# Transformer block: gated delta rule, Fourier and MLA branches, modulation, FFN

A Trainium2 kernel in Tile, and a series of changes to it. Each change is traced through the code, then its result is given.

The kernel normalises 256 latent and 256 context tokens, applies a scale and a shift computed from `c` and `c_ctx`, projects the result, runs three token-mixing branches, merges them with gates and ends in a feed-forward network. Most weight products split each fp32 operand into a high and a low F32R part, and `mm3` adds three matmuls into PSUM. The object `od` fixes the issue order under `tc.manual_schedule()`, interleaving a stream of PE jobs with generator chains, and Tile adds the semaphores and the slot waits. PSUM holds four rotating `acc` slots in `psa` and the tags `p0` to `p3` of `psb`, each with one slot. SBUF pools are opened and closed from both sides during the kernel, so later pools take over the bytes of closed ones.

## The inputs

The reference program's inputs, by name, type and shape:

~~~text
x: float32 [1, 256, 2048]
c: float32 [1, 2048]
ctx: float32 [1, 256, 2048]
c_ctx: float32 [2048]
w_ada: float32 [1, 2048, 12288]
b_ada: float32 [1, 12288]
norm_g: float32 [1, 4, 2048]
w_in: float32 [1, 2048, 12128]
dn_conv: float32 [1, 5, 3072]
dn_a_log: float32 [1, 2, 8]
dn_dt_bias: float32 [1, 2, 8]
dn_norm_g: float32 [1, 128]
mla_q_norm_g: float32 [1, 512]
mla_kv_norm_g: float32 [1, 256]
w_uq: float32 [1, 512, 1536]
w_ukv: float32 [1, 256, 2048]
w_branch: float32 [1, 3, 1024, 2048]
w_out: float32 [1, 2048, 2048]
w_ffn_in: float32 [1, 2048, 11264]
w_ffn_out: float32 [1, 5632, 2048]
~~~

## The kernel

This version passes the check below. Parts that the changes do not touch are left out, as marked.

~~~python
from contextlib import ExitStack
import numpy as np
import concourse.bass as bass
import concourse.tile as tile
from concourse import mybir
from concourse._compat import with_exitstack
F32 = mybir.dt.float32
F32R = mybir.dt.float32r
AF = mybir.ActivationFunctionType
ALU = mybir.AluOpType
AX = mybir.AxisListType
P = 128
D = 2048
KT = D // P
TL = 256
TC = 256
EPS = 1e-6
NH = 8
FF = 5632
NF = FF // P
Q0, K0, V0, Z0, B0, CQ0, CKV0, KR0, U0, G0 = 0, 1024, 2048, 3072, 4096, 4128, 4640, 4896, 4960, 5984
MLA_SCALE = 192.0 ** -0.5
BIG = 1e30
SEQ = "v0 v1 b2 q0 q1 e0 z0 z1 g10 g11 g12 g13 g00 f0 u0 u1 g01 g02 g03 g20 g21 g22 g23"
COLS = {"b2": (B0 + 448, 416)}
COLS.update({f"{n}{s}": (c + s * 512, 512) for n, c in (("v", V0), ("q", Q0), ("z", Z0), ("u", U0)) for s in range(2)})
COLS.update({f"g{b}{s}": (G0 + b * D + s * 512, 512) for b in range(3) for s in range(4)})
KC = 2
WE = KC * 512
RAWB = 4
ARAWB = 2
XT = 4
SLACK = 100.0
DEP = 127.0
XLAT = 100.0
SCD = 5
FIND = 1.0
CK = 0.4
WB = 4
AHEAD = 2
BGI = 5000.0
BGI2 = 2700.0
BGI3 = 3000.0
LIM = 6000.0
def bcast_rows(ap, offset, n):
    return bass.AP(tensor=ap.tensor, offset=ap.offset + offset, ap=[[0, P], [1, n]])
def free_len(ap):
    n = 1
    for d in ap.shape[1:]:
        n *= d
    return n
class Event:
    def __init__(self, at=None):
        self.at = at
class Engine:
    def __init__(self, order, eng, cost):
        self.order, self.eng, self.cost, self.busy, self.last = order, eng, cost, 0.0, None
        self.marks = False
# ... lines 59 to 89 left out
    def now(self):
        return self.pe_t
# ... lines 92 to 102 left out
    def dve_cost(self, name, out, a, k):
        n = free_len(out) if name != "tensor_reduce" else free_len(k["in_"])
        src = k.get("in0", k.get("in_"))
        fast = name == "memset" or name in ("tensor_copy", "tensor_scalar") and src.space != bass.MemoryType.PSUM
        fixed = 130.0 if name in ("tensor_scalar", "scalar_tensor_tensor") else 65.0
        return fixed + n * (0.52 if fast else 6.4 if name == "reciprocal" else 1.04)
    def act_cost(self, name, out, a, k):
        if name != "activation":
            return 60.0
        scale = k.get("scale", a[4] if len(a) > 4 else 1.0)
        fixed = 60.0 if (a[1] if len(a) > 1 else k["in_"]).space == bass.MemoryType.PSUM else 90.0
        return fixed + free_len(out) * 0.833 + 95.0 * ("accum_out" in k) + 126.0 * (not isinstance(scale, float))
    def pool_cost(self, name, out, a, k):
        if name == "dma_start":
            return 1000.0
        n = free_len(out)
        return 500.0 + 165.0 * n if k.get("op") == ALU.pow else 100.0 + n * (2.2 if name == "tensor_tensor" else 1.3)
    def dma(self, out, in_):
        self.sync.dma_start(out=out, in_=in_)
        size = 4
        for d in out.shape:
            size *= d
        self.dma_busy = max(self.dma_busy, self.pe_t) + size / 360.0
        return Event(self.dma_busy + 2100.0)
    def add(self, gen, delay=0.0):
        done = Event()
        self.chains.append([max(self.pe_t, self.mark) + delay * 1000, gen, done])
        return done
    def fire(self, ev, delay=0.0):
        ev.at = max(self.pe_t, self.dve.busy, self.act.busy) + delay * 1000
    def ready(self, c):
        return c[0].at if isinstance(c[0], Event) else c[0]
# ... lines 135 to 142 left out
    def force(self, gen):
        self.step(next(c for c in self.chains if c[1] is gen))
# ... lines 145 to 168 left out
    def until(self, *evs):
        while any(e.at is None for e in evs):
            self.once()
    def drain(self):
        while self.cur is not None or self.jobs:
            self.once()
    def finish(self):
        while self.chains or self.cur is not None or self.jobs:
            self.once()
# ... lines 178 to 199 left out
def kernel_body(ctx, tc, x, c, ctx_in, c_ctx, w_ada, b_ada, norm_g, w_in, dn_conv, dn_a_log, dn_dt_bias,
# ... lines 201 to 217 left out
    const = ctx.enter_context(tc.tile_pool(name="const", bufs=1))
    wp = ctx.enter_context(tc.tile_pool(name="wp", bufs=WB))
    psa = ctx.enter_context(tc.tile_pool(name="psa", bufs=4, space=bass.MemoryType.PSUM))
    psb = ctx.enter_context(tc.tile_pool(name="psb", bufs=1, space=bass.MemoryType.PSUM))
    dram = ctx.enter_context(tc.tile_pool(name="dram", bufs=1, space=bass.MemoryType.DRAM))
    ctx.enter_context(tc.manual_schedule())
    def dump(name, ap):
        if name in dbg:
            nc.gpsimd.dma_start(out=dbg[name], in_=ap)
    def acc():
        return psa.tile([P, 512], F32, tag="acc", name="acc")
    def pst(i):
        return psb.tile([P, 512], F32, tag=f"p{i}", name=f"p{i}")
    def acopy(o, i, scale=1.0):
        act.activation(o, i, AF.Copy, bias=0.0, scale=scale)
    def vcopy(o, i):
        dve.tensor_copy(out=o, in_=i)
    def vmul(o, i, col):
        dve.tensor_scalar(out=o, in0=i, scalar1=col, scalar2=None, op0=ALU.mult)
    def amul(o, i, col):
        act.activation(o, i, AF.Copy, bias=0.0, scale=col)
    def split(hi, lo, src, eng=None):
        acopy(hi, src)
        (eng or dve).tensor_tensor(out=lo, in0=src, in1=hi.bitcast(F32), op=ALU.subtract)
    def wview(t, kt, n):
        return t[:, : kt * n].rearrange("p (a b) -> p a b", b=n)
    def mm3(o, ah, al, bh, bl, start, stop):
        pe.matmul(o, ah, bh, start=start, stop=False, skip_group_check=True)
        pe.matmul(o, ah, bl, start=False, stop=False, skip_group_check=True)
        pe.matmul(o, al, bh, start=False, stop=stop, skip_group_check=True)
    def mm3s(o, prods):
        for i, (ah, al, bh, bl) in enumerate(prods):
            mm3(o, ah, al, bh, bl, i == 0, i == len(prods) - 1)
    def transpose4(pt, src, n=4):
        for b in range(n):
            pe.transpose(pt[:, b * P : (b + 1) * P], src[:, b * P : (b + 1) * P], ident)
# ... lines 254 to 261 left out
    def load_to(i):
        while wptr[0] < min(i, len(tiles)):
            src, kt, n = tiles[wptr[0]]
            raw = wview(wp.tile([P, WE], F32, tag="raw", name="raw", bufs=RAWB), kt, n)
            raws[wptr[0]] = raw, od.dma(out=raw, in_=src)
            wptr[0] += 1
    def get(i, ahead=AHEAD):
        split_to(i + ahead + 1, i + 1)
        hi, lo, t = got.pop(i)
        od.pe_t = max(od.pe_t, t)
        return hi, lo
    def split_to(i, must=0, eng=None):
        while wptr[1] < min(i, len(tiles)):
# ... lines 275 to 281 left out
            hi = wview(wp.tile([P, WE], F32R, tag="hi", name="hi"), kt, n)
            lo = wview(wp.tile([P, WE], F32R, tag="lo", name="lo"), kt, n)
            split(hi, lo, raws.pop(j)[0], eng)
            got[j] = (hi, lo, max(act.busy, (eng or dve).busy))
            wptr[1] += 1
# ... lines 287 to 296 left out
    wb = {}
    for nm in SEQ.split():
        if nm in COLS:
            wb[nm] = reserve(w_in, 0, *COLS[nm], KT)
# ... lines 301 to 312 left out
    def g_fm(base, nk, xs, evac):
        nb = tiles[base][2] // P
        accs = [acc() for _ in range(nb)]
        for kk in range(nk):
# ... lines 317 to 319 left out
            for b in range(nb):
                bs = slice(b * P, (b + 1) * P)
                for i, (xh, xl) in enumerate(xs):
                    o = accs[b][:, i * 256 : (i + 1) * 256]
                    mm3(o, wh[:, k, bs], wl[:, k, bs], xh[:, kk, :], xl[:, kk, :], kk == 0 and i == 0, kk == nk - 1)
# ... lines 325 to 331 left out
    def g_tm(base, nk, n, toks, evac, kt=KC):
        accs = [acc() for _ in toks]
        for kk in range(nk):
            k = kk % kt
            if k == 0:
                wh, wl = get(base + kk // kt)
            for i, (xh, xl, ts) in enumerate(toks):
                mm3(accs[i][:, :n], xh[:, kk, ts], xl[:, kk, ts], wh[:, k, :], wl[:, k, :], kk == 0, kk == nk - 1)
                if kk == nk - 1:
# ... lines 341 to 346 left out
    def job(f, *a, **k):
        od.jobs.append(lambda: f(*a, **k))
    cs = const.tile([P, 9, P], F32, name="cs")
    ident, ones, tri_f, tri_b, m_strict, m_up, m_lo, _, rotm = (cs[:, i, :] for i in range(9))
    rp = const.tile([P, 2, 128], F32, name="rp")
    rpT = const.tile([P, 2, 256], F32, name="rpT")
    pc = const.tile([P, 96 + 70 + 120], F32, name="pc")
    bA = pc[:, 0:96]
    gB = pc[:, 96:166]
    cw = pc[:, 166:286]
    sc = const.tile([P, KT, 32], F32, name="sc")
    modT = const.tile([P, 6, KT, 2], F32, name="modT")
    dtb = const.tile([P, 16], F32, name="dtb")
    alog = const.tile([P, 16], F32, name="alog")
    dng = const.tile([P, P], F32, name="dng")
    nhalf = const.tile([P, 8], F32, name="nhalf")
    ba = const.tile([P, 4, 32], F32, name="ba")
    dg = const.tile([P, 8, 64], F32, name="dg")
    small = ctx.enter_context(tc.tile_pool(name="small", bufs=8))
    adap = ctx.enter_context(tc.tile_pool(name="adap", bufs=2))
    es_h2 = ExitStack()
    hl = es_h2.enter_context(tc.tile_pool(name="hl", bufs=1))
    xj_l = [hl.tile([P, 2, D], (F32, F32R)[i], tag=f"hl{i}", name=f"xl{i}") for i in range(2)]
    es_ml = ExitStack()
    ml = es_ml.enter_context(tc.tile_pool(name="ml", bufs=1, side="right"))
    cq = ml.tile([P, 2, 512], F32, name="cq")
    ckv = ml.tile([P, 4, 256], F32, name="ckv")
    kr = ml.tile([P, 4, 64], F32, name="kr")
    es_hc = ExitStack()
    hc = es_hc.enter_context(tc.tile_pool(name="hc", bufs=1, side="right", reuse_waits="tile"))
    xj_c = [hc.tile([P, 2, D], (F32, F32R)[i], tag=f"hc{i}", name=f"xc{i}") for i in range(2)]
    es_zp = ExitStack()
    zp = es_zp.enter_context(tc.tile_pool(name="zp", bufs=3, reuse_waits="tile"))
    es_tp = ExitStack()
    tp = es_tp.enter_context(tc.tile_pool(name="tp", bufs=1, side="right", reuse_waits="tile"))
    xnT = [tp.tile([P, KT, 256], F32, name=f"xnT{i}") for i in range(2)]
    def rstd_of(ss, n, scale):
        r = small.tile([P, 8], F32, tag="rstd", name="rstd")[:, :n]
        dve.tensor_scalar(out=r, in0=ss, scalar1=scale, scalar2=EPS, op0=ALU.mult, op1=ALU.add)
        pool.tensor_tensor(out=r, in0=r, in1=nhalf[:, :n], op=ALU.pow)
        return r
    def token_rstd(src, junk):
        ss = small.tile([P, 1], F32, tag="ss", name="ss")
        act.activation(junk, src, AF.Square, accum_out=ss)
        return rstd_of(ss, 1, 1.0 / src.shape[-1])
    tk = [slice(0, P), slice(P, 2 * P)]
    cc = small.tile([P, 2, KT], F32, tag="cc", name="cc", bufs=1)
    pl = cq.rearrange("p a (b c) -> p (a b) c", c=P)
    def load_tokens(w, src):
        for t in range(2):
            od.dma(out=w[0][:, t, :], in_=src[t * P : (t + 1) * P, :])
        return [(w[0][:, t, :], w[1][:, t, :]) for t in range(2)]
    x_l = load_tokens(xj_l, x)
    nc.scalar.dma_start(out=cc[:, 0, :], in_=c[0].rearrange("(p j) -> p j", j=KT))
    nc.scalar.dma_start(out=cc[:, 1, :], in_=c_ctx.rearrange("(p j) -> p j", j=KT))
    nc.scalar.dma_start(out=cs, in_=cst)
    nc.scalar.dma_start(out=pl[:96, 0, :], in_=b_ada[0].rearrange("(r p) -> r p", p=P))
    nc.scalar.dma_start(out=pl[:64, 1, :], in_=norm_g[0].rearrange("i (r p) -> (i r) p", p=P))
    nc.scalar.dma_start(out=pl[64:68, 1, :], in_=mla_q_norm_g[0].rearrange("(r p) -> r p", p=P))
    nc.scalar.dma_start(out=pl[68:70, 1, :], in_=mla_kv_norm_g[0].rearrange("(r p) -> r p", p=P))
    nc.scalar.dma_start(out=pl[:120, 2, :], in_=dn_conv[0].rearrange("t (r p) -> (t r) p", p=P))
    nc.gpsimd.dma_start(out=rp, in_=rope.rearrange("(t p) n -> p t n", p=P))
    nc.gpsimd.dma_start(out=rpT, in_=ropet)
    nc.gpsimd.dma_start(out=dtb, in_=bcast_rows(dn_dt_bias, 0, 16))
    nc.gpsimd.dma_start(out=alog, in_=bcast_rows(dn_a_log, 0, 16))
    nc.gpsimd.dma_start(out=dng, in_=bcast_rows(dn_norm_g, 0, P))
# ... lines 413 to 415 left out
    def load_a01():
        if alist:
            r, m, jc = alist.pop(0)
            if an[0] % (XT + ARAWB) < XT:
                w = tp.tile([P, 8, P], F32, tag="xt", name="xt", bufs=XT)
            else:
                w = wview(wp.tile([P, WE], F32, tag="araw", name="araw", bufs=ARAWB), 8, P)
            an[0] += 1
            c0 = m * D + r * P
            od.dma(out=w, in_=w_ada_v[:, jc : jc + 8, c0 : c0 + P])
            a01.append((m, jc, w))
# ... lines 427 to 432 left out
    dve.memset(nhalf, -0.5)
    dve.memset(sc, 0.0)
    act.activation(sc[:, :, 0:2].rearrange("p j t -> p t j"), cc, AF.Silu)
    for i, (n, o) in enumerate(((96, 0), (70, 96), (120, 166))):
        t = pst(2)
        pe.transpose(t[:, :n], pl[:n, i, :], ident[:n, :n])
        vcopy(pc[:, o : o + n], t[:, :n])
    def ada_mm(pa):
        m, jc, w = a01.pop(0)
        for j in range(8):
            q = 32 * (j % 4)
            pe.matmul(pa[q : q + 32, m * P : (m + 1) * P], sc[:, jc + j, :], w[:, j, :], start=m == 1 and jc + j < 4,
                      stop=jc + j >= KT - 4, skip_group_check=True)
        load_a01()
    def ada_ev(pa):
        ev = adap.tile([P, 256], F32, tag="aacc", name="ev")
        vcopy(ev, pa[:, 0:256])
        return ev
    def ada_fin(r, pa, ev):
        pt = pa[:, 256:512]
        transpose4(pt, ev, 2)
        v = modT[:, 0:2, r, :]
        dve.tensor_reduce(out=v, in_=pt.rearrange("p (m t c) -> p m c t", m=2, t=4)[:, :, 0:2, :], axis=AX.X,
                          op=ALU.add)
        dve.tensor_tensor(out=v, in0=v, op=ALU.add,
                          in1=bA[:, 0 : 2 * KT].rearrange("p (m k) -> p m k", m=2)[:, :, r : r + 1].to_broadcast([P, 2, 2]))
    def scale_cols(m, k0, n, g, w):
        v = modT[:, m, k0 : k0 + n, 0:w]
        gg = gB[:, g * KT + k0 : g * KT + k0 + n].unsqueeze(2).to_broadcast([P, n, w])
        dve.scalar_tensor_tensor(out=v, in0=v, scalar=1.0, in1=gg, op0=ALU.add, op1=ALU.mult)
    def modulate(xnT, dst, k, which):
        v = xnT[:, k, :]
        dve.tensor_scalar(out=v, in0=v, scalar1=modT[:, 1, k, which : which + 1],
                          scalar2=modT[:, 0, k, which : which + 1], op0=ALU.mult, op1=ALU.add)
        split(dst[0][:, k, :], dst[1][:, k, :], v)
    def norm_tokens(xts, dst):
        for xt, junk in xts:
            r = token_rstd(xt, junk)
            vmul(xt, xt, r)
        for t, (xt, _) in enumerate(xts):
            for j in range(4):
                pt = pst(2 + j % 2)
                transpose4(pt, xt[:, j * 512 : (j + 1) * 512])
                (vcopy if j % 2 else acopy)(dst[:, j * 4 : j * 4 + 4, tk[t]], pt.rearrange("p (b t) -> p b t", b=4))
            yield
    pa = pst(0)
    for _ in norm_tokens(x_l, xnT[1]):
        ada_mm(pa)
    for _ in range(2):
        ada_mm(pa)
    ada_fin(0, pa, ada_ev(pa))
    hTl = [hl.tile([P, KT, TL], F32R, tag=f"hl{i}", name=f"hTl{i}") for i in range(2)]
    scale_cols(1, 0, 1, 0, 2)
    modulate(xnT[1], hTl, 0, 0)
    startw = {}
    kacc = [acc() for _ in range(4)]
    def col_step(o2, wh, wl, kk, xs=(0, 1)):
        for i in xs:
            xh, xl = xcl[i]
            mm3(o2[:, i * 256 : (i + 1) * 256], wh, wl, xh[:, kk, :], xl[:, kk, :], kk == 0 and i == 1, kk == KT - 1)
    def weights(kk):
        if kk % KC == 0:
            startw["k"] = get(bk0[kk // KC], 1)
            startw["b"] = get(bb0[kk // KC], 1)
# ... lines 497 to 505 left out
    k0_step(0, xs=(1,))
    for _ in norm_tokens(x_c, xnT[0]):
        pass
    hTc = [hc.tile([P, KT, TC], F32R, tag=f"hc{i}", name=f"hTc{i}") for i in range(2)]
    xcl[0] = tuple(hTc)
    modulate(xnT[0], hTc, 0, 1)
    lat_toks = [(hTl[0], hTl[1], s) for s in tk]
    ctx_toks = [(hTc[0], hTc[1], s) for s in tk]
    xl_ = [tuple(hTl)]
    def apply_round(r):
        scale_cols(1, r, 1, 0, 2)
        modulate(xnT[0], hTc, r, 1)
        modulate(xnT[1], hTl, r, 0)
    al = [pst(2), pst(3)]
    def b0_step(kk):
        wh, wl = startw["b"]
        k = kk % KC
        for i, (xh, xl, ts) in enumerate(lat_toks + ctx_toks):
            o, n = (al[i][:, 0:448], 448) if i < 2 else (al[0][:, 448 + (i - 2) * 32 : 480 + (i - 2) * 32], 32)
            mm3(o, xh[:, kk, ts], xl[:, kk, ts], wh[:, k, :n], wl[:, k, :n], kk == 0 and i < 2, kk == KT - 1)
    xa = [zp.tile([P, 512], F32, tag="sg", name="xa") for _ in range(2)]
    xa += [ckv[:, 2 * i : 2 * i + 2, :].rearrange("p a b -> p (a b)") for i in range(2)]
    def x0_step(u):
# ... lines 529 to 532 left out
        for k in range(4):
            for i, (xh, xl) in enumerate(xcl):
                wh, wl = (v[:, k, b % 2 * P : (b % 2 + 1) * P] for v in startw["x"])
                mm3(o[:, i * 256 : (i + 1) * 256], wh, wl, xh[:, 4 * g + k, :], xl[:, 4 * g + k, :],
                    k == 0 and i == 0, k == 3)
        if g == 0:
            vcopy(xa[b], o)
        else:
            dve.tensor_tensor(out=xa[b], in0=o, in1=xa[b], op=ALU.add)
    for r in range(1, KT):
        pa = pst(0)
        for _ in range(4):
            ada_mm(pa)
        if r > 1:
            weights(r - 1)
        ev = ada_ev(pa)
        k0_step(r - 1, xs=(1, 0) if r > 1 else (0,))
        ada_fin(r, pa, ev)
        apply_round(r)
        b0_step(r - 1)
# ... lines 553 to 556 left out
    bd = es_bd.enter_context(tc.tile_pool(name="bd", bufs=1, reuse_waits="tile"))
    es_cv = ExitStack()
    cv = es_cv.enter_context(tc.tile_pool(name="cv", bufs=1, reuse_waits="tile"))
    qkvd = [dram.tile([P, 2048], F32, name=f"qkvd{h}") for h in range(NH)]
    yd = [dram.tile([P, NH, 256], F32, name=f"yd{i}") for i in range(2)]
    def conv_worker(b, a, blk, regions, kind, h):
# ... lines 563 to 568 left out
        if b < 4:
            ai = cv.tile([P, 512], F32, tag=f"ai{b}", name="ai", bufs=1)
# ... lines 571 to 573 left out
        def gen(q):
            o = cv.tile([P, 512], F32, tag=f"cvo{q}", name="cvo")
# ... lines 576 to 578 left out
            for t, os, is_ in ((0, (2, 256), (0, 254)), (1, (1, 256), (0, 255)), (3, (0, 255), (1, 256)),
# ... lines 580 to 585 left out
                if t == 1 or t == 4:
                    yield 0.0
            act.activation(o[:, :n], o[:, :n], AF.Silu)
            yield 0.4
            pt = pst(cvn[0] % 2)
            cvn[0] += 1
            transpose4(pt, o, nch)
            if kind == "v":
                kt = cv.tile([P, 512], F32, tag=f"kT{q}", name="vt")
# ... lines 595 to 598 left out
            junk = cv.tile([P, P], F32, tag="sqj", name="sqj")
            ss = small.tile([P, 4], F32, tag="ss4", name="ss4")
            for i in range(nch):
                act.activation(junk, pt[:, i * P : (i + 1) * P], AF.Square, accum_out=ss[:, i : i + 1])
            kt = cv.tile([P, 4, P], F32, tag=f"kt{q}", name="kt")
# ... lines 604 to 616 left out
            kT = cv.tile([P, 512], F32, tag=f"kT{q}", name="kT")
# ... lines 618 to 628 left out
        def f(b, a):
            i = strip * 4 + b % 4
            g = conv_worker(b, a, off + i, regions, kind, i)
            cvq.append(g)
# ... lines 633 to 661 left out
    def bg_load():
        if bgl and len(bgr) < ARAWB and not bgp[0]:
            src, fn = bgl.pop(0)
            raw = wview(wp.tile([P, WE], F32, tag="araw", name="araw", bufs=ARAWB), KC, 512)
            bgr.append((raw, fn, od.dma(out=raw, in_=src)))
# ... lines 667 to 677 left out
    def ada_bg(m, s):
        c0 = m * D + s * 512
        box = []
        def f(w):
            if not box:
                box.extend((adap.tile([P, 512], F32, tag="aacc", name="aacc"), 0))
            a, j = box
            wj, col = w[:, j % KC, :], sc[:, j, 0:1]
            if j == 0:
                vmul(a, wj, col)
            else:
                dve.scalar_tensor_tensor(out=a, in0=wj, scalar=col, in1=a, op0=ALU.mult, op1=ALU.add)
            box[1] = j + 1
            if j + 1 == KT:
                bgf[0] += 1
                od.add(fin_cols(m, s, a), FIND)
            return (j + 1) % KC == 0
# ... lines 695 to 716 left out
    rowd = {m: dram.tile([KT, P], F32, name=f"rowd{m}") for m in (2, 5)}
    def row_out(m):
# ... lines 719 to 721 left out
        g = small.tile([64, P], F32, tag="gcr", name="rowm", bufs=1)[:KT]
# ... lines 723 to 725 left out
    def load_rows(m, G):
        yield ada_in[m]
        od.dma(out=G, in_=bcast_rows(rowd[m], 0, D))
        yield
# ... lines 730 to 744 left out
    def mla_prep():
        for src in [cq[:, i, :] for i in range(2)] + [ckv[:, i, :] for i in range(4)]:
            r = token_rstd(src, zp.tile([P, 512], F32, tag="sg", name="nj")[:, : src.shape[-1]])
# ... lines 748 to 750 left out
        krs = zp.tile([P, 512], F32, tag="sg", name="krs")[:, 0:64]
# ... lines 752 to 759 left out
    gcd = dram.tile([64, P], F32, name="gcd")
    def nview(t):
        return t.rearrange("p (h d c) -> p h d c", h=NH, d=2)
    def decay():
        a_in = ba[:, :, 16:32].rearrange("p c (d h) -> p d c h", d=2)
        b_in = ba[:, :, 0:16].rearrange("p c (d h) -> p d c h", d=2)
        t2 = small.tile([P, 4, 16], F32, tag="g2", name="g2", bufs=1)
        t3 = small.tile([P, 4, 16], F32, tag="g3", name="g3", bufs=1)
# ... lines 768 to 779 left out
        for d in range(2):
            dve.scalar_tensor_tensor(out=nview(gg)[:, :, d, :].rearrange("p h c -> p c h"),
                                     in0=t2[:, :, d * 8 : d * 8 + 8], scalar=-1.0,
                                     in1=alog[:, d * 8 : d * 8 + 8].unsqueeze(1).to_broadcast([P, 4, 8]),
                                     op0=ALU.mult, op1=ALU.mult)
        yield 0.5
        pg = pst(2)
        pgv = pg[:, 0:64].rearrange("p (d h c) -> p d h c", d=2, h=NH)
        for d, tri in enumerate((tri_f, tri_b)):
            pe.matmul(pgv[:, d], tri, nview(gg)[:, :, d, :], start=True, stop=True, skip_group_check=True)
        pe.matmul(pg[:, 64:128], ones, gg, start=True, stop=True, skip_group_check=True)
        vcopy(nview(gc), pgv.rearrange("p d h c -> p h d c"))
        vcopy(tot, pg[:, 64:128])
        dve.tensor_tensor(out=kf, in0=tot, in1=gc, op=ALU.subtract)
        yield 0.5
# ... lines 795 to 797 left out
        pt = pst(3)
        pe.transpose(pt[:64, :P], gc, ident)
        gcr = small.tile([64, P], F32, tag="gcr", name="gcr", bufs=1)
        vcopy(gcr, pt[:64, :P])
        yield 1.5
        od.dma(out=gcd, in_=gcr)
        dve.scalar_tensor_tensor(out=nview(nb_)[:, :, 0, :], in0=nview(nb_)[:, :, 0, :], scalar=-1.0,
                                 in1=nview(be)[:, :, 0, :], op0=ALU.mult, op1=ALU.mult)
        vmul(nview(nb_)[:, :, 1, :], nview(nb_)[:, :, 1, :], -1.0)
        for d, op in enumerate((ALU.add, ALU.subtract)):
            v = nview(lb)[:, :, d, :]
            dve.tensor_tensor(out=v, in0=v, in1=nview(gc)[:, :, d, :], op=op)
    dec_done = od.add(decay(), 1.0)
    Ad = [dram.tile([P, 8, P], F32, name=f"Ad{h}") for h in range(NH)]
    Xd = [dram.tile([P, 2, 1024], F32, name=f"Xd{g}") for g in range(2)]
    def build_A(hs):
        def load(h):
            kT = bd.tile([P, 512], F32, tag=f"kTa{h % 2}", name="kTa")
            od.dma(out=kT, in_=qkvd[h][:, 0:512])
            gb = bd.tile([P, 8, P], F32, tag=f"gcB{h % 2}", name="gcB")
            return kT, gb, od.dma(out=gb, in_=bcast_rows(gcd, h * 1024, 1024).rearrange("p (n f) -> p n f", n=8))
        for h in hs:
            yield k_in[h]
            kT, gb, e = load(h)
            yield e
            for d, op in enumerate((ALU.subtract, ALU.add)):
                v = gb[:, d * 4 : d * 4 + 4, :]
                dve.tensor_tensor(out=v, in0=v, in1=m_strict.unsqueeze(1).to_broadcast([P, 4, P]), op=op)
# ... lines 826 to 841 left out
    def solve32(g):
        LX = bd.tile([P, 2, 32, 32], F32, tag="LX", name="LX")
        L, X = LX[:, 0], LX[:, 1]
        tm = bd.tile([P, 256], F32, tag="tm", name="tm")
# ... lines 846 to 855 left out
        for j in range(31):
# ... lines 857 to 861 left out
            if j % 2 == 1:
                yield 0.3
        vcopy(L, X.rearrange("p i j -> p j i"))
        yield 0.3
        od.dma(out=Xd[g][:, 0, :], in_=X.rearrange("p i j -> p (i j)"))
# ... lines 867 to 879 left out
    def ev_u(s):
        def f(i, a):
            if i == 0:
                us.append(ft.tile([P, 2, 512], F32, name=f"us{s}"))
            acopy(us[s][:, i, :], a)
            if i == 1:
                od.fire(u_in[s])
# ... lines 887 to 889 left out
    def fourier():
        csr = ft.tile([P, 2, 512], F32, name="csr")
        od.dma(out=csr, in_=dft.rearrange("(t p) n -> p t n", p=P))
        for g in range(4):
            if g % 2 == 0:
                yield u_in[g // 2]
            ph = ft.tile([P, 2, 512], F32, tag="ph", name="ph")
# ... lines 897 to 904 left out
            for cb in range(2):
# ... lines 906 to 910 left out
                yt = ft.tile([P, 256], F32, tag="yt", name="yt")
                vcopy(yt, a[:, :256])
                yield 0.2
                e = od.dma(out=yd[1][:, g * 2 + cb, :], in_=yt)
        yield e
        es_ft.close()
        yr1 = es_y1.enter_context(tc.tile_pool(name="yr1", bufs=1, reuse_waits="tile")).tile([P, NH, 256], F32, name="yr1")
        od.dma(out=yr1, in_=yd[1])
        bx["yr", 1] = [yr1[:, 0:4, :], yr1[:, 4:8, :]]
    def ev_z(strip):
        def f(i, a):
            s = zp.tile([P, 4, P], F32, tag="sg", name="zs")
            act.activation(s.rearrange("p h d -> p (h d)"), a, AF.Silu)
            dve.tensor_tensor(out=s, in0=s, in1=dng.unsqueeze(1).to_broadcast([P, 4, P]), op=ALU.mult)
            def spill():
                yield 0.3
                for h in range(4):
                    od.dma(out=qkvd[strip * 4 + h][:, 1792 + i * P : 1920 + i * P], in_=s[:, h, :])
                if strip == 1 and i == 1:
                    od.fire(z_done, 2.0)
            od.add(spill())
        return f
    sgd = [dram.tile([P, 2, D], F32, name=f"sgd{i}") for i in range(3)]
    spills = []
    def ev_gate(br, s):
        def f(i, a):
            t = zp.tile([P, 512], F32, tag="sg", name="sg")
            act.activation(t, a, AF.Tanh, scale=0.5)
            def spill():
                yield 0.2
                od.dma(out=sgd[br][:, i, s * 512 : (s + 1) * 512], in_=t)
            spills.append(od.add(spill()))
        return f
    def mark(f):
        od.jobs.append(f)
    z_done = Event()
    ft_open = Event()
    for nm in SEQ.split():
        i = int(nm[-1])
        if nm[0] in "kvq":
# ... lines 951 to 968 left out
    es_y1 = ExitStack()
    bx = {}
    ft = es_ft.enter_context(tc.tile_pool(name="ft", bufs=1, reuse_waits="tile"))
    ft_done = od.add(fourier())
# ... lines 973 to 979 left out
    dl = es_dl.enter_context(tc.tile_pool(name="dl", bufs=1, side="right", reuse_waits="tile"))
    Tb = [dl.tile([P, 8, P], F32, name=f"Tb{i}") for i in range(2)]
    Vb = [dl.tile([P, 8, P], F32, name=f"Vb{i}") for i in range(2)]
# ... lines 983 to 986 left out
    def tri_inverse(h):
        g, hh = h // 4, h % 4
        T, V = Tb[h % 2], Vb[h % 2]
        if h >= 2:
            yield scan_done[h - 2]
        A = dl.tile([P, 8, P], F32, tag=f"A{h % 2}", name="Al")
        od.dma(out=A, in_=Ad[h])
        for b in range(4):
            r0 = hh * 32 + b * 8
            bs = slice(b * 32, b * 32 + 32)
            for i, t in enumerate((T, V)):
                e = od.dma(out=t[bs, :, bs], in_=Xd[g][r0 : r0 + 8, i, :].rearrange("n (i j) -> i n j", i=32))
            yield 2.0
# ... lines 1000 to 1010 left out
        Ps = dl.tile([P, 8, 32], F32, tag="Ps", name="Ps")
        acopy(Ps[s0].rearrange("p n j -> p (n j)"), p1[s0, 0:256])
        vcopy(Ps[s2].rearrange("p n j -> p (n j)"), p2[s2, 0:256])
        yield 0.4
        p1, p2 = pst(0), pst(1)
# ... lines 1016 to 1033 left out
        P64 = dl.tile([P, 8, 64], F32, tag="P64", name="P64")
# ... lines 1035 to 1047 left out
    def load_hk(h):
        hk = dl.tile([P, 2048], F32, tag="hk", name="hk", bufs=2)
        od.dma(out=hk, in_=qkvd[h])
        gl = dl.tile([P, 2, 2, P], F32, tag=f"gl{h % 2}", name="gl")
        for d in range(2):
            e = od.dma(out=gl[:, d], in_=bcast_rows(gcd, h * 1024 + d * 512 + 256, 256).rearrange(
                "p (n f) -> p n f", n=2))
        return hk, gl, e
    def scan(h, hk, gl, e):
        yield e
        T, V = Tb[h % 2], Vb[h % 2]
# ... lines 1059 to 1061 left out
        DT = dl.tile([P, 2, 2, P], F32, tag="DT", name="DT")
        qe = dl.tile([P, 2, 2, P], F32, tag="qe", name="qe")
        bv = dl.tile([P, 4, P], F32, tag="bv", name="bv")
# ... lines 1065 to 1068 left out
        for st in range(3):
            for d in range(2):
                c_ = order[st][d]
                kd[st, d] = dl.tile([P, P], F32, tag=f"kd{st}{d}", name="kd")
# ... lines 1073 to 1081 left out
        S = [None, None]
        Sb, vn = {}, {}
        for st in range(4):
            cs_ = order[st]
            ps = [pst(2), pst(3)]
            R = [bv[:, cs_[0], :], vt_[:, cs_[1], :]]
            if st:
                for d in range(2):
                    pe.matmul(ps[d][:, 0:P], kT[:, cs_[d], :], S[d], start=True, stop=True)
                for d in range(2):
                    b = R[d]
                    R[d] = dl.tile([P, P], F32, tag=f"R{d}", name="R")
# ... lines 1094 to 1099 left out
            for d in range(2):
                v_ = dl.tile([P, P], F32, tag=f"vn{d}", name="vn", bufs=3)
# ... lines 1102 to 1112 left out
            for d in range(2):
                Sn = dl.tile([P, P], F32, tag=f"S{d}", name="S", bufs=4)
                if st == 0:
                    vcopy(Sn, ps[d][:, 2 * P : 3 * P])
                else:
                    dve.scalar_tensor_tensor(out=Sn, in0=S[d], scalar=col(egl, d, cs_[d]), in1=ps[d][:, 2 * P : 3 * P],
# ... lines 1119 to 1128 left out
        yt = dl.tile([P, 2, P], F32, tag="yt", name="yt")
        ss = small.tile([P, 2], F32, tag="ss2", name="ss2")
        po = [pst(2), pst(3)]
        for c_ in range(2):
# ... lines 1133 to 1136 left out
            junk = dl.tile([P, P], F32, tag="oj", name="oj")
# ... lines 1138 to 1148 left out
        yT = dl.tile([P, 256], F32, tag="yT", name="yT")
# ... lines 1150 to 1152 left out
    def tris():
        for h in range(NH):
            yield from tri_inverse(h)
    def scans():
        yield z_done
        nxt = load_hk(0)
        for h in range(NH):
            cur = nxt
            g = scan(h, *cur)
            for i, r in enumerate(g):
                if i == 2 and h + 1 < NH:
                    nxt = load_hk(h + 1)
                yield r
# ... lines 1166 to 1168 left out
    def split_yr(idx, k):
        yhl = bx["yhl"]
        split(yhl[:, 0, k : k + 2, :], yhl[:, 1, k : k + 2, :], bx["yr", idx][k // 4][:, k % 4 : k % 4 + 2, :])
    def branch_strip(idx, s, mode):
        if s == 0:
            if idx == 2:
                yield ml_done
            bx["yhl"] = hl.tile([P, 2, NH, 256], F32R, tag="hl1", name="yhl")
            for k in range(0, NH, 2):
                split_yr(idx, k)
            if idx == 2:
                od.fire(at_free)
                yield 0.0
        yhl = bx["yhl"]
        toks = [(yhl[:, 0], yhl[:, 1], t) for t in tk]
        ss_ = slice(s * 512, (s + 1) * 512)
        box = []
        def f(i, a):
            m, sg = bx["mg"][:, i, ss_], box[0][:, i, :]
            if mode == 0:
                dve.scalar_tensor_tensor(out=m, in0=sg, scalar=1.0, in1=a, op0=ALU.add, op1=ALU.mult)
                return
            dve.scalar_tensor_tensor(out=sg, in0=sg, scalar=1.0, in1=a, op0=ALU.add, op1=ALU.mult)
            dve.tensor_tensor(out=m, in0=m, in1=sg, op=ALU.add)
            if mode == 2:
                od.add(to_mT(s, i, m), 0.0)
        for kk, r in enumerate(g_tm(wb["br", idx, s], 8, 512, toks, f)):
            yield r
            if kk == (2 if mode == 0 and s == 0 else 0):
                if mode == 0 and s == 0:
                    yield from spills[-4:]
                    es_y1.close()
                    es_zp.close()
                    bx["brp"] = es_br.enter_context(tc.tile_pool(name="br", bufs=2, reuse_waits="tile"))
                    bx["mg"] = hl.tile([P, 2, D], F32, tag="hl0", name="mg")
                    od.fire(br_open)
                box.append(bx["brp"].tile([P, 2, 512], F32, tag="sgl", name="sgl"))
                od.dma(out=box[0], in_=sgd[idx][:, :, ss_])
    br_open = Event()
    at_free = Event()
    def load_dn():
        yield br_open
        yield dl_done
        while ("yr", 0) not in bx:
            yr = [bx["brp"].tile([P, 4, 256], F32, tag="yr", name="yr") for _ in range(2)]
            for q in range(2):
                e = od.dma(out=yr[q], in_=yd[0][:, q * 4 : q * 4 + 4, :])
            bx["yr", 0] = yr
        yield e
    dn_in = od.add(load_dn())
    def to_mT(s, i, m):
# ... lines 1220 to 1222 left out
        ptv = pt.rearrange("p (b t) -> p b t", b=4)
        mT = bx["mT"]
        th, tl_ = mT[0][:, s * 4 : s * 4 + 4, tk[i]], mT[1][:, s * 4 : s * 4 + 4, tk[i]]
        acopy(th, ptv, 0.5)
# ... lines 1227 to 1230 left out
    def mraw(src, n):
        raw = wview(wp.tile([P, WE], F32, tag="araw", name="mraw", bufs=ARAWB), 2, n)
        od.dma(out=raw, in_=src)
        return raw
# ... lines 1235 to 1258 left out
    at = es_at.enter_context(tc.tile_pool(name="at", bufs=1, side="right", reuse_waits="tile"))
    cqT = [at.tile([P, 4, 256], F32R, name=f"cqT{i}") for i in range(2)]
    ckvT = [at.tile([P, 2, 512], F32R, name=f"ckvT{i}") for i in range(2)]
    krT = [at.tile([P, 512], F32R, name=f"krT{i}") for i in range(2)]
    ym = at.tile([P, NH, 256], F32, name="ym")
    def mtake(n, tag):
        raw = mq.pop(0)
        hi = wview(at.tile([P, 2 * n], F32R, tag=tag + "h", name="mhi"), 2, n)
        lo = wview(at.tile([P, 2 * n], F32R, tag=tag + "l", name="mlo"), 2, n)
        if n == 512:
            split(hi, lo, raw)
        else:
            rv = raw.rearrange("p k (h e) -> p k h e", e=192)
            for e0, e1, o in ((0, 128, 0), (128, 192, 256)):
                split(*(v[:, :, o : o + 2 * (e1 - e0)].rearrange("p k (h e) -> p k h e", h=2) for v in (hi, lo)),
                      rv[:, :, :, e0:e1])
        nx = next(mld, None)
# ... lines 1276 to 1278 left out
    def mla_norm():
        krd = at.tile([P, 2, 512], F32, tag="kn0", name="krd")[:, 0, :].rearrange("p (i a e) -> p i a e", i=4, a=2)
        for a in range(2):
            vcopy(krd[:, :, a, :], kr)
        yield 0.0
        pt = pst(3)
        transpose4(pt, krd.rearrange("p i a e -> p (i a e)"))
        split(krT[0], krT[1], pt)
        nlist = [(ckv[:, i, :], 2, 68, ckvT, tk4[i]) for i in range(4)] + [(cq[:, i, :], 4, 64, cqT, tk4[i]) for i in range(2)]
        for q, (src, nb, gcol, dst, ts) in enumerate(nlist):
            pt = pst(q % 2)
            transpose4(pt, src, nb)
            t = at.tile([P, 512], F32, tag=f"vt{q % 2}", name="ns").rearrange("p (a b) -> p a b", a=4)[:, :nb, :]
            dve.tensor_tensor(out=t, in0=pt[:, : nb * P].rearrange("p (b t) -> p b t", b=nb),
                              in1=gB[:, gcol : gcol + nb].unsqueeze(2).to_broadcast([P, nb, P]), op=ALU.mult)
            split(dst[0][:, :, ts], dst[1][:, :, ts], t)
            if q % 2:
                yield 0.0
# ... lines 1297 to 1300 left out
    def pair(tag, shape):
        return [at.tile(shape, F32R, tag=f"{tag}{i}", name=f"{tag}{i}") for i in range(2)]
    def proj_k(w, kn, j, bank):
        a = pst(bank)
        bs = slice(j * 256, j * 256 + P)
        mm3s(a, [(w[0][:, k, bs], w[1][:, k, bs], ckvT[0][:, k, :], ckvT[1][:, k, :]) for k in range(2)])
        split(kn[0][:, j, :], kn[1][:, j, :], a)
    def proj_v(w, vt, t, bank):
        a = pst(bank)
        wv = [v.rearrange("p k (h e) -> p k h e", e=256)[:, :, :, 128:256] for v in w]
        mm3s(a[:, :256].rearrange("p (h e) -> p h e", h=2),
             [(ckvT[0][:, k, tk4[t]], ckvT[1][:, k, tk4[t]], wv[0][:, k], wv[1][:, k]) for k in range(2)])
        split(vt[0][:, t, :], vt[1][:, t, :], a[:, :256])
    def proj_q(w, kc, aq):
        for j in range(3):
# ... lines 1316 to 1319 left out
    def q_banks(b0, b1):
        a0, a1 = pst(b0), pst(b1)
        return [a0[:, 0:256], a0[:, 256:512], a1[:, 0:256], a1[:, 256:512]]
    qrf = pp[0].rearrange("p (a b) -> p a b", a=2)
    def q_evac(aq, qn):
        acopy(qrf[:, 0, :], aq[2])
        for j in range(2):
            split(qn[0][:, j, :], qn[1][:, j, :], aq[j])
# ... lines 1328 to 1333 left out
    def mla_main():
# ... lines 1335 to 1356 left out
        for pr in range(4):
# ... lines 1358 to 1360 left out
            def scores(u):
# ... lines 1362 to 1366 left out
                mx = small.tile([P, 1], F32, tag="mx", name="mx")
# ... lines 1368 to 1370 left out
            def expo(u):
                a, mx = sc_[u]
                sm[u] = small.tile([P, 1], F32, tag="sm", name="sm")
                act.activation(pp[u], a, AF.Exp, bias=mx, scale=MLA_SCALE, accum_out=sm[u])
            def norm(u):
                dve.reciprocal(out=sm[u], in_=sm[u])
                vmul(pp[u], pp[u], sm[u])
            def turn(u, bank):
                pt = pst(bank)
                transpose4(pt, pp[u])
                split(pT[0][:, :, tk[u % 2]], pT[1][:, :, tk[u % 2]], pt.rearrange("p (b t) -> p b t", b=4))
            def values(j, bank, o):
                a = pst(bank)
                mm3s(a[:, :256], [(vt[0][:, k, hs_[j]], vt[1][:, k, hs_[j]], pT[0][:, k, :], pT[1][:, k, :])
                                  for k in range(4)])
                acopy(o, a[:, :256])
# ... lines 1387 to 1450 left out
    yp = es_y.enter_context(tc.tile_pool(name="yp", bufs=1, side="right", reuse_waits="tile"))
    G = yp.tile([P, D], F32, name="G")
    job(load_rows, 2, G)
    bx["mT"] = [yp.tile([P, KT, 256], F32R, name=f"mT{i}") for i in range(2)]
    y = yp.tile([P, 2, D], F32, name="y")
# ... lines 1456 to 1461 left out
    ssy = small.tile([P, 2, 5], F32, tag="ssy", name="ssy", bufs=1)
    ssx = small.tile([P, 2, 4], F32, tag="ssx", name="ssx", bufs=1)
    def ev_y(y, G, c0, n, s, bufs=2):
        def f(i, a):
            ys = slice(c0, c0 + n)
            sq = yp.tile([P, 512], F32, tag="sq", name="sq", bufs=bufs)[:, :n]
            act.activation(sq, a, AF.Square, accum_out=ssy[:, i, s : s + 1])
            dve.tensor_tensor(out=y[:, i, ys], in0=a, in1=G[:, ys], op=ALU.mult)
# ... lines 1470 to 1478 left out
    def load_x(t):
        if t == 0:
            bx["yq"] = es_yq.enter_context(tc.tile_pool(name="yq", bufs=2, reuse_waits="tile"))
        v = bx["yq"].tile([P, D], F32, tag="xr", name="xr")
# ... lines 1483 to 1485 left out
    def sum_rstd(ss4):
        ss = small.tile([P, 1], F32, tag="ss", name="ss")
        dve.tensor_reduce(out=ss, in_=ss4, axis=AX.X, op=ALU.add)
        return rstd_of(ss, 1, 1.0 / D)
    x1d = dram.tile([P, 2, D], F32, name="x1d")
    h2 = [hl.tile([P, KT, 256], F32R, tag=f"hl{i}", name=f"h2{i}") for i in range(2)]
    r2 = [None, None]
    h2_in = [[Event() for _ in range(4)] for _ in range(2)]
    def x1_chain(t):
        r = sum_rstd(ssy[:, t, :])
        yield 1.0
        for s in range(4):
# ... lines 1498 to 1500 left out
            sq = yp.tile([P, 512], F32, tag="sq", name="sq", bufs=2)
# ... lines 1502 to 1508 left out
        dr = yp.tile([P, P], F32, tag=f"dr{t}", name="dr")
# ... lines 1510 to 1512 left out
        for j in range(4):
            pt = pst(2 * t + j % 2)
            hs = yp.tile([P, 4, P], F32, tag="hs", name="hs", bufs=4)
# ... lines 1516 to 1553 left out
    def open_hid():
        es_yq.close()
        es_y.close()
        hp = ctx.enter_context(tc.tile_pool(name="hp", bufs=1, side="right", reuse_waits="tile"))
        fx["sgp"] = es_sg.enter_context(tc.tile_pool(name="sgp", bufs=2, reuse_waits="tile"))
        fx["hid"] = [hp.tile([P, NF, 256], F32R, name=f"hid{i}") for i in range(2)]
    for s in range(4):
        ada_bg(5, s)
    def to_hid(s, sg):
        yield 0.0
        hid = fx["hid"]
        split(hid[0][:, s * 4 : s * 4 + 4, :], hid[1][:, s * 4 : s * 4 + 4, :], sg)
    def ffn_in(s):
# ... lines 1567 to 1570 left out
        def ev_g(b, a):
            if b == 0:
                if s == 0:
                    open_hid()
                box.append(fx["sgp"].tile([P, 4, 256], F32, tag="sgf", name="sgf"))
# ... lines 1576 to 1597 left out
    yp = ctx.enter_context(tc.tile_pool(name="fp", bufs=1, reuse_waits="tile"))
    G5 = yp.tile([P, D], F32, name="G5")
    yo = yp.tile([P, 2, D], F32, name="yo")
    x1 = yp.tile([P, 2, D], F32, name="x1")
    od.dma(out=x1, in_=x1d)
    h_toks = [(hid[0], hid[1], s) for s in tk]
    def expand_g5():
        while bgl or bgr or bgf[0]:
            bg_tick(True)
            yield Event(od.pe_t + 1000.0)
        yield from load_rows(5, G5)
# ... lines 1609 to 1621 left out
        def step(i, kk, w):
            mm3(accs[i], hid[0][:, kk, tk[i]], hid[1][:, kk, tk[i]], w[0][:, kk % KC, :], w[1][:, kk % KC, :], kk == 0,
                kk == NF - 1)
# ... lines 1625 to 1641 left out
def constants():
# ... lines 1643 to 1656 left out
    col = np.tile(np.arange(64, dtype=np.float32), TL // 64)
# ... lines 1658 to 1661 left out
    ropet = np.stack([np.tile(np.cos(a).T, (2, 1)), np.tile(sn.T, (2, 1))], axis=1).astype(np.float32)
# ... lines 1663 to 1672 left out
_INS = ['x', 'c', 'ctx', 'c_ctx', 'w_ada', 'b_ada', 'norm_g', 'w_in', 'dn_conv', 'dn_a_log', 'dn_dt_bias', 'dn_norm_g',
        'mla_q_norm_g', 'mla_kv_norm_g', 'w_uq', 'w_ukv', 'w_branch', 'w_out', 'w_ffn_in', 'w_ffn_out']
_OUTS = [((1, 256, 2048), 'float32')]
def kernel(**inputs):
# ... lines 1677 to 1684 left out
    for name, v in host.items():
        a = np.ascontiguousarray(v)
        arrays[f"in_{name}_dram"] = a
        args.append(nc.dram_tensor(f"in_{name}_dram", a.shape, _mybir.dt.from_np(a.dtype), kind="ExternalInput").ap())
    for i, (shape, dtype) in enumerate(_OUTS):
        dt = _mybir.dt.from_np(np.dtype(dtype))
        args.append(nc.dram_tensor(f"out_{i}_dram", shape, dt, kind="ExternalOutput").ap())
# ... lines 1692 to 1696 left out
~~~

## The check

Each version is built for the chip and then run in the instruction-level simulator with its race detector on. The run must end, and the outputs must be finite and agree with the reference within bounds. A version can fail by a data race (a PSUM bank conflict among them), a semaphore race, a deadlock, NaN or inf, wrong values, a read of memory that it has not written, or a refusal by the build. The simulator fills memory that was never written with NaN and refuses most reads of bytes that still belong to an earlier tile. Tile gives a tile its slot at its first write; tiles of one tag take their slots in the order in which the code first writes them, while other ready work may be reordered; a deadlock over slots is found when the kernel is built.

## Change 1, to the kernel above

~~~diff
--- before.py
+++ after.py
@@ -397,19 +397,14 @@
             od.dma(out=w[0][:, t, :], in_=src[t * P : (t + 1) * P, :])
         return [(w[0][:, t, :], w[1][:, t, :]) for t in range(2)]
     x_l = load_tokens(xj_l, x)
-    nc.scalar.dma_start(out=cc[:, 0, :], in_=c[0].rearrange("(p j) -> p j", j=KT))
-    nc.scalar.dma_start(out=cc[:, 1, :], in_=c_ctx.rearrange("(p j) -> p j", j=KT))
-    nc.scalar.dma_start(out=cs, in_=cst)
-    nc.scalar.dma_start(out=pl[:96, 0, :], in_=b_ada[0].rearrange("(r p) -> r p", p=P))
-    nc.scalar.dma_start(out=pl[:64, 1, :], in_=norm_g[0].rearrange("i (r p) -> (i r) p", p=P))
-    nc.scalar.dma_start(out=pl[64:68, 1, :], in_=mla_q_norm_g[0].rearrange("(r p) -> r p", p=P))
-    nc.scalar.dma_start(out=pl[68:70, 1, :], in_=mla_kv_norm_g[0].rearrange("(r p) -> r p", p=P))
-    nc.scalar.dma_start(out=pl[:120, 2, :], in_=dn_conv[0].rearrange("t (r p) -> (t r) p", p=P))
-    nc.gpsimd.dma_start(out=rp, in_=rope.rearrange("(t p) n -> p t n", p=P))
-    nc.gpsimd.dma_start(out=rpT, in_=ropet)
-    nc.gpsimd.dma_start(out=dtb, in_=bcast_rows(dn_dt_bias, 0, 16))
-    nc.gpsimd.dma_start(out=alog, in_=bcast_rows(dn_a_log, 0, 16))
-    nc.gpsimd.dma_start(out=dng, in_=bcast_rows(dn_norm_g, 0, P))
+    nc.sync.dma_start(out=cs, in_=cst)
+    nc.sync.dma_start(out=cc[:, 0, :], in_=c[0].rearrange("(p j) -> p j", j=KT))
+    nc.sync.dma_start(out=cc[:, 1, :], in_=c_ctx.rearrange("(p j) -> p j", j=KT))
+    nc.gpsimd.dma_start(out=pl[:96, 0, :], in_=b_ada[0].rearrange("(r p) -> r p", p=P))
+    nc.gpsimd.dma_start(out=pl[:64, 1, :], in_=norm_g[0].rearrange("i (r p) -> (i r) p", p=P))
+    nc.gpsimd.dma_start(out=pl[64:68, 1, :], in_=mla_q_norm_g[0].rearrange("(r p) -> r p", p=P))
+    nc.gpsimd.dma_start(out=pl[68:70, 1, :], in_=mla_kv_norm_g[0].rearrange("(r p) -> r p", p=P))
+    nc.gpsimd.dma_start(out=pl[:120, 2, :], in_=dn_conv[0].rearrange("t (r p) -> (t r) p", p=P))
     w_ada_v = w_ada.rearrange("(p j) n -> p j n", j=KT)
     a01, an = [], [0]
     alist = [(r, m, jc) for r in range(KT) for m in (1, 0) for jc in (0, 8)]
@@ -471,13 +466,18 @@
             vmul(xt, xt, r)
         for t, (xt, _) in enumerate(xts):
             for j in range(4):
-                pt = pst(2 + j % 2)
+                pt = pst(1 + (t * 4 + j) % 3)
                 transpose4(pt, xt[:, j * 512 : (j + 1) * 512])
                 (vcopy if j % 2 else acopy)(dst[:, j * 4 : j * 4 + 4, tk[t]], pt.rearrange("p (b t) -> p b t", b=4))
             yield
     pa = pst(0)
     for _ in norm_tokens(x_l, xnT[1]):
         ada_mm(pa)
+    nc.gpsimd.dma_start(out=rp, in_=rope.rearrange("(t p) n -> p t n", p=P))
+    nc.gpsimd.dma_start(out=rpT, in_=ropet)
+    nc.gpsimd.dma_start(out=dtb, in_=bcast_rows(dn_dt_bias, 0, 16))
+    nc.gpsimd.dma_start(out=alog, in_=bcast_rows(dn_a_log, 0, 16))
+    nc.gpsimd.dma_start(out=dng, in_=bcast_rows(dn_norm_g, 0, P))
     for _ in range(2):
         ada_mm(pa)
     ada_fin(0, pa, ada_ev(pa))
~~~

The change moves the startup loads from the scalar queue to the sync and gpsimd queues, issues the `rp` to `dng` loads after the first `norm_tokens` loop, and rotates `norm_tokens` over three PSUM tags. Two things are to be checked: whether `p1`, `p2` and `p3` hold no live data when `norm_tokens` writes them, and whether each moved load precedes the first reader of its tile.

`psb` has `bufs=1`, so each tag is one slot. `1 + (t * 4 + j) % 3` gives 1, 2, 3, 1 for the first token tile and 2, 3, 1, 2 for the second. Each tile is written by `transpose4` and read by the one copy on the next line, so a tag's next tile waits only for that copy. Before the first loop `p2` carried the three `pc` tiles, each emptied by its `vcopy`. `pa` sits in `p0`, outside the rotation, and `kacc` comes from `psa`. `al = [pst(2), pst(3)]` stands after the second `norm_tokens` loop and is first written in `b0_step`. No live sum is overwritten.

`cs`, `cc` and all `pl` rows are loaded ahead of the Silu and the transposes. The rows number 96, 64 + 4 + 2 = 70, and 120, which matches `pl[:n, i, :]`. Tile makes each reader wait for its load, whichever queue issued it. `norm_tokens` and `ada_mm` touch none of `rp`, `rpT`, `dtb`, `alog` and `dng`. `alog` is read in `decay` and `dng` in `ev_z`, both issued later. No printed line between the old place of these loads and the new one reads their tiles, so every printed reader still follows its load.

Verdict: it passes the check.

Result: the version passed the check.

## Change 2, on top of change 1

~~~diff
--- before.py
+++ after.py
@@ -397,14 +397,15 @@
             od.dma(out=w[0][:, t, :], in_=src[t * P : (t + 1) * P, :])
         return [(w[0][:, t, :], w[1][:, t, :]) for t in range(2)]
     x_l = load_tokens(xj_l, x)
-    nc.sync.dma_start(out=cs, in_=cst)
-    nc.sync.dma_start(out=cc[:, 0, :], in_=c[0].rearrange("(p j) -> p j", j=KT))
-    nc.sync.dma_start(out=cc[:, 1, :], in_=c_ctx.rearrange("(p j) -> p j", j=KT))
-    nc.gpsimd.dma_start(out=pl[:96, 0, :], in_=b_ada[0].rearrange("(r p) -> r p", p=P))
-    nc.gpsimd.dma_start(out=pl[:64, 1, :], in_=norm_g[0].rearrange("i (r p) -> (i r) p", p=P))
-    nc.gpsimd.dma_start(out=pl[64:68, 1, :], in_=mla_q_norm_g[0].rearrange("(r p) -> r p", p=P))
-    nc.gpsimd.dma_start(out=pl[68:70, 1, :], in_=mla_kv_norm_g[0].rearrange("(r p) -> r p", p=P))
+    nc.sync.dma_start(out=cs[:, 0, :], in_=cst[:, 0, :])
+    for t, v in enumerate((c[0], c_ctx)):
+        nc.sync.dma_start(out=cc[:, t, :], in_=v.rearrange("(p j) -> p j", j=KT))
+    nc.sync.dma_start(out=pl[:96, 0, :], in_=b_ada[0].rearrange("(r p) -> r p", p=P))
+    nc.sync.dma_start(out=pl[:64, 1, :], in_=norm_g[0].rearrange("i (r p) -> (i r) p", p=P))
+    nc.sync.dma_start(out=pl[64:68, 1, :], in_=mla_q_norm_g[0].rearrange("(r p) -> r p", p=P))
+    nc.sync.dma_start(out=pl[68:70, 1, :], in_=mla_kv_norm_g[0].rearrange("(r p) -> r p", p=P))
     nc.gpsimd.dma_start(out=pl[:120, 2, :], in_=dn_conv[0].rearrange("t (r p) -> (t r) p", p=P))
+    nc.gpsimd.dma_start(out=cs[:, 1:, :], in_=cst[:, 1:, :])
     w_ada_v = w_ada.rearrange("(p j) n -> p j n", j=KT)
     a01, an = [], [0]
     alist = [(r, m, jc) for r in range(KT) for m in (1, 0) for jc in (0, 8)]
@@ -427,11 +428,6 @@
         load_a01()
     dve.memset(nhalf, -0.5)
     dve.memset(sc, 0.0)
-    act.activation(sc[:, :, 0:2].rearrange("p j t -> p t j"), cc, AF.Silu)
-    for i, (n, o) in enumerate(((96, 0), (70, 96), (120, 166))):
-        t = pst(2)
-        pe.transpose(t[:, :n], pl[:n, i, :], ident[:n, :n])
-        vcopy(pc[:, o : o + n], t[:, :n])
     def ada_mm(pa):
         m, jc, w = a01.pop(0)
         for j in range(8):
@@ -464,6 +460,7 @@
         for xt, junk in xts:
             r = token_rstd(xt, junk)
             vmul(xt, xt, r)
+        yield
         for t, (xt, _) in enumerate(xts):
             for j in range(4):
                 pt = pst(1 + (t * 4 + j) % 3)
@@ -471,13 +468,20 @@
                 (vcopy if j % 2 else acopy)(dst[:, j * 4 : j * 4 + 4, tk[t]], pt.rearrange("p (b t) -> p b t", b=4))
             yield
     pa = pst(0)
-    for _ in norm_tokens(x_l, xnT[1]):
-        ada_mm(pa)
+    for i, _ in enumerate(norm_tokens(x_l, xnT[1])):
+        if i:
+            ada_mm(pa)
+        else:
+            act.activation(sc[:, :, 0:2].rearrange("p j t -> p t j"), cc, AF.Silu)
     nc.gpsimd.dma_start(out=rp, in_=rope.rearrange("(t p) n -> p t n", p=P))
     nc.gpsimd.dma_start(out=rpT, in_=ropet)
     nc.gpsimd.dma_start(out=dtb, in_=bcast_rows(dn_dt_bias, 0, 16))
     nc.gpsimd.dma_start(out=alog, in_=bcast_rows(dn_a_log, 0, 16))
     nc.gpsimd.dma_start(out=dng, in_=bcast_rows(dn_norm_g, 0, P))
+    for i, (n, o) in enumerate(((96, 0), (70, 96), (120, 166))):
+        t = pst(2)
+        pe.transpose(t[:, :n], pl[:n, i, :], ident[:n, :n])
+        vcopy(pc[:, o : o + n], t[:, :n])
     for _ in range(2):
         ada_mm(pa)
     ada_fin(0, pa, ada_ev(pa))
~~~

The change splits the `cs` load, moves most `pl` loads to the sync queue, adds a `yield` to `norm_tokens`, and moves the Silu and the `pc` transposes later. Two things are to be checked: whether four `ada_mm` calls, all after the Silu write of `sc`, precede `ada_fin(0, ...)`, and whether `pc` is filled from `pl` before `bA` and `gB` are read.

`alist` gives round 0 the entries `(m, jc)` = (1, 0), (1, 8), (0, 0), (0, 8). `norm_tokens` now yields three times: after the scaling, then after each of two token tiles. Pass 0 issues the Silu, passes 1 and 2 call `ada_mm`, and `for _ in range(2)` adds two calls, so four calls consume the four entries. `dve.memset(sc, 0.0)` precedes the Silu and all four calls follow it, so Tile orders memset, Silu and matmuls through `sc`. Each `m` gets 2 × 8 = 16 = `KT` terms.

The `pl` loads and both parts of `cs`, whose plane 0 is `ident`, are still issued before any transpose. The last `norm_tokens` tile has index 7 and tag 1 + 7 % 3 = 2. Its `vcopy` frees the single `p2` slot for the first `pc` transpose, and each further `pc` tile follows its predecessor's `vcopy`. All three copies into `pc` precede `ada_fin(0, pa, ada_ev(pa))`, which reads `bA`, and `scale_cols(1, 0, 1, 0, 2)`, which reads `gB`. Tile makes both readers wait for the copies.

Verdict: it passes the check.

Result: the version passed the check.

## Change 3, on top of change 1

~~~diff
--- before.py
+++ after.py
@@ -471,8 +471,11 @@
                 (vcopy if j % 2 else acopy)(dst[:, j * 4 : j * 4 + 4, tk[t]], pt.rearrange("p (b t) -> p b t", b=4))
             yield
     pa = pst(0)
-    for _ in norm_tokens(x_l, xnT[1]):
-        ada_mm(pa)
+    for i, _ in enumerate(norm_tokens(x_l, xnT[1])):
+        if i:
+            ada_mm(pa)
+        else:
+            act.activation(sc[:, :, 0:2].rearrange("p j t -> p t j"), cc, AF.Silu)
     nc.gpsimd.dma_start(out=rp, in_=rope.rearrange("(t p) n -> p t n", p=P))
     nc.gpsimd.dma_start(out=rpT, in_=ropet)
     nc.gpsimd.dma_start(out=dtb, in_=bcast_rows(dn_dt_bias, 0, 16))
~~~

The change makes the loop over `norm_tokens(x_l, xnT[1])` issue a Silu activation into `sc` on its first pass and call `ada_mm` on later passes. Two things are to be checked: whether the `ada_mm` calls before `ada_fin(0, ...)` cover all four `alist` entries of round 0, and whether `sc` holds the Silu of `cc` at every matmul that reads it.

`alist` holds four entries per round, in the order `(m, jc)` = (1, 0), (1, 8), (0, 0), (0, 8). `norm_tokens` has one `yield`, inside its loop over two token tiles, so the caller's loop makes two passes. Pass 0 issues the Silu and pass 1 calls `ada_mm` once. `for _ in range(2)` adds two calls, which makes three. Entry (0, 8) is still in `a01` when `ada_fin(0, pa, ada_ev(pa))` runs. The shift in `modT[:, 0, 0, :]` is then summed over 8 of the 16 values of `jc + j`.

The shortage carries on. Round 1 pops (0, 8) of round 0, then (1, 0), (1, 8), (0, 0) of round 1. The matmuls of (1, 0) with `start` true clear the written bits of the whole bank in all four quadrants, as the Trainium skill's PSUM page states, so (0, 0) overwrites the leftover columns. Each later round again lacks its own (0, 8).

`sc` itself is right: the earlier Silu stays, and the second writes the same values before any `ada_mm`. `modulate` adds truncated shifts, and the output is finite but wrong.

Verdict: it gives wrong values.

Result: the version gave wrong values.

~~~text
output 0 (1, 256, 2048): relative error 2.278e-01 (under 2e-2 is asked for); farthest at (0, 96, 1154): 2.152106285095215 for -1.4699299335479736
~~~

## Change 4, on top of change 1

~~~diff
--- before.py
+++ after.py
@@ -427,11 +427,6 @@
         load_a01()
     dve.memset(nhalf, -0.5)
     dve.memset(sc, 0.0)
-    act.activation(sc[:, :, 0:2].rearrange("p j t -> p t j"), cc, AF.Silu)
-    for i, (n, o) in enumerate(((96, 0), (70, 96), (120, 166))):
-        t = pst(2)
-        pe.transpose(t[:, :n], pl[:n, i, :], ident[:n, :n])
-        vcopy(pc[:, o : o + n], t[:, :n])
     def ada_mm(pa):
         m, jc, w = a01.pop(0)
         for j in range(8):
@@ -478,6 +473,10 @@
     nc.gpsimd.dma_start(out=dtb, in_=bcast_rows(dn_dt_bias, 0, 16))
     nc.gpsimd.dma_start(out=alog, in_=bcast_rows(dn_a_log, 0, 16))
     nc.gpsimd.dma_start(out=dng, in_=bcast_rows(dn_norm_g, 0, P))
+    for i, (n, o) in enumerate(((96, 0), (70, 96), (120, 166))):
+        t = pst(2)
+        pe.transpose(t[:, :n], pl[:n, i, :], ident[:n, :n])
+        vcopy(pc[:, o : o + n], t[:, :n])
     for _ in range(2):
         ada_mm(pa)
     ada_fin(0, pa, ada_ev(pa))
~~~

The change deletes the Silu activation and the `pc` transpose loop after the memsets, and inserts the transpose loop after the `dng` load. Two things are to be checked: whether `pc` is filled from `pl` before `ada_fin` reads `bA` and `scale_cols` reads `gB`, and whether `sc[:, :, 0:2]` holds the Silu of `cc` when `ada_mm` reads it.

The moved loop copies the three transposed blocks into `pc[:, 0:96]`, `pc[:, 96:166]` and `pc[:, 166:286]`. It stands before `for _ in range(2)`, hence before `ada_fin(0, pa, ada_ev(pa))` reads `bA` and before `scale_cols(1, 0, 1, 0, 2)` reads `gB`. `pl` and `cs` are loaded earlier, and the `p2` slot passes on after the last `norm_tokens` copy. Tile orders these reads after the `vcopy` calls, so this place holds.

`dve.memset(sc, 0.0)` writes all of `sc`. The deleted `act.activation(sc[:, :, 0:2]...` carried the Silu of `cc` into its first two columns, and the inserted lines contain only the transposes and their copies into `pc`. From the memset to the end of round 0 every line is printed, and none writes `sc` again. All four `ada_mm` calls therefore multiply `w` by a zero `sc[:, jc + j, :]`. `pa[:, 0:256]`, its copy `ev` and the reduced sum are zero.

After the add of `bA`, `modT[:, 0:2, 0, :]` holds the bias alone. `scale_cols` and `modulate` apply a scale and shift that ignore `c` and `c_ctx`. The values are finite and wrong.

Verdict: it gives wrong values.

Result: the version gave wrong values.

~~~text
output 0 (1, 256, 2048): relative error 4.082e-01 (under 2e-2 is asked for); farthest at (0, 32, 1154): -1.5914881229400635 for 2.2933084964752197
~~~

## Change 5, on top of change 2

~~~diff
--- before.py
+++ after.py
@@ -920,7 +920,7 @@
         es_ft.close()
         yr1 = es_y1.enter_context(tc.tile_pool(name="yr1", bufs=1, reuse_waits="tile")).tile([P, NH, 256], F32, name="yr1")
         od.dma(out=yr1, in_=yd[1])
-        bx["yr", 1] = [yr1[:, 0:4, :], yr1[:, 4:8, :]]
+        bx["yr"] = [yr1[:, 0:4, :], yr1[:, 4:8, :]]
     def ev_z(strip):
         def f(i, a):
             s = zp.tile([P, 4, P], F32, tag="sg", name="zs")
@@ -1170,16 +1170,16 @@
     dl_done = od.add(scans())
     od.add(tris())
     es_br = ExitStack()
-    def split_yr(idx, k):
+    def split_yr(k):
         yhl = bx["yhl"]
-        split(yhl[:, 0, k : k + 2, :], yhl[:, 1, k : k + 2, :], bx["yr", idx][k // 4][:, k % 4 : k % 4 + 2, :])
+        split(yhl[:, 0, k : k + 2, :], yhl[:, 1, k : k + 2, :], bx["yr"][k // 4][:, k % 4 : k % 4 + 2, :])
     def branch_strip(idx, s, mode):
         if s == 0:
             if idx == 2:
                 yield ml_done
             bx["yhl"] = hl.tile([P, 2, NH, 256], F32R, tag="hl1", name="yhl")
             for k in range(0, NH, 2):
-                split_yr(idx, k)
+                split_yr(k)
             if idx == 2:
                 od.fire(at_free)
                 yield 0.0
~~~

The change stores the `yr1` views under `bx["yr"]` instead of `bx["yr", 1]`, and drops the `idx` argument of `split_yr`, which now reads `bx["yr"]`. Two things are to be checked: whether `yr1` still owns its bytes at every `split_yr` call, given `es_y1.close()`, and whether `bx["yr"]` holds the output of branch `idx` whenever `branch_strip` fills `yhl`.

`yr1` takes 8 × 256 × 4 = 8 KiB per partition, opened above `zp`, whose three `sg` slots take 6 KiB. The mode 0 strip with `s == 0` calls `es_y1.close()` and `es_zp.close()`, then opens `br` in that space. Two `sgl` slots of 4 KiB make 8 KiB, which passes the 6 KiB and reaches `yr1`. Tile releases `yr1` only after all its readers, and now each later branch's `split_yr` is one.

The `sgl` load on `yr1`'s bytes therefore waits for those reads. Mode 0's `f` on VectorE needs that load as `sg`, and the later `split_yr` subtracts stand behind `f`. The Trainium skill's PSUM page calls that queue strict FIFO, so nothing behind `f` runs. `p0` has one slot: a tile whose evacuation stands behind `f` keeps it, and the PE stops at the next matmul into a new `p0` tile. `f` waits for the load, the load for `yr1`, and `yr1` for reads behind `f`.

At the second place, `load_dn` still stores `bx["yr", 0]`, which `split_yr` ignores, so later branches would reuse Fourier data. The build deadlocks before any value is computed.

Verdict: it deadlocks.

Result: the version deadlocked.

~~~text
DeadlockException: Deadlock detected!
Tile p0_10181 (needed by I-10183, InstMatmult from kernel.py::77) is waiting for a slot of tag 'p0' (without tag= or offset=, a tile's tag is its name) of pool 'psb' (bufs=1); all of that tag's slots are held by p0_10135.
If the tiles on a line above must be live at the same time, raise bufs= for their tag or give some of them another tag.
  line 1696, in kernel: with _tile.TileContext(nc) as tc:
~~~
